# A change to a kernel

A Trainium2 kernel in raw Bass. Each change is traced through the code before it is run; then its result is given, and at the end why.

## The inputs

From the reference program:

~~~python
D_MODEL = 1024
BATCH = 1
SEQ = 512
DEPTH = 1
MEM_LEN = 256
ATT_W = D_MODEL // 2
ATT_HD = 64
ATT_HEADS = ATT_W // ATT_HD
DILATED = ((128, 1), (512, 4), (2048, 16))
BLK = 128
ML_W = D_MODEL // 2
ML_HEADS = 4
ML_HD = ML_W // ML_HEADS
CHUNK = 128
CONV_K = 4
MIX_W = ATT_W + ML_W
SPLITS = [ATT_W, 2 * ATT_W, 3 * ATT_W, 3 * ATT_W + 2 * ML_W, 3 * ATT_W + 3 * ML_W, 3 * ATT_W + 4 * ML_W]
W_IN = 3 * ATT_W + 4 * ML_W + 2 * ML_HEADS
XA_HEADS = 4
XA_HD = D_MODEL // XA_HEADS
D_FF = ((8 * D_MODEL // 3 + 255) // 256) * 256
REL_BUCKETS = 32
REL_MAX_DIST = 2048
ALPHA = (2 * DEPTH) ** 0.25
BETA = (8 * DEPTH) ** -0.25
LN_EPS = 1e-5
NEG = -1e30
kernel_name = 'hymba_dilated_mlstm_macaron_deepnorm'
_drawn_inputs = setup_inputs
def setup_inputs(seed: int = 0) -> dict:
    key = jax.random.key(seed)
    ks = jax.random.split(key, 20)
    f32 = jnp.float32
    nrm = lambda k, shape, scale: jax.random.normal(k, shape, f32) * scale
    return {
        'x': nrm(ks[0], (BATCH, SEQ, D_MODEL), 1.0),
        'mem': nrm(ks[1], (BATCH, MEM_LEN, D_MODEL), 1.0),
        'rel_bias': nrm(ks[2], (REL_BUCKETS, ATT_HEADS), 0.1),
        'ln_g': 1.0 + nrm(ks[3], (DEPTH, 4, D_MODEL), 0.02),
        'ln_b': nrm(ks[4], (DEPTH, 4, D_MODEL), 0.02),
        'ffn_w_gate': nrm(ks[5], (DEPTH, 2, D_MODEL, D_FF), D_MODEL ** -0.5),
        'ffn_w_up': nrm(ks[6], (DEPTH, 2, D_MODEL, D_FF), D_MODEL ** -0.5),
        'ffn_w_down': nrm(ks[7], (DEPTH, 2, D_FF, D_MODEL), BETA * D_FF ** -0.5),
        'w_in': nrm(ks[8], (DEPTH, D_MODEL, W_IN), D_MODEL ** -0.5),
        'conv_w': nrm(ks[9], (DEPTH, CONV_K, 2 * ML_W), CONV_K ** -0.5),
        'conv_b': nrm(ks[10], (DEPTH, 2 * ML_W), 0.02),
        'ig_bias': nrm(ks[11], (DEPTH, ML_HEADS), 0.1),
        'fg_bias': jnp.linspace(3.0, 6.0, ML_HEADS, dtype=f32)[None] + nrm(ks[12], (DEPTH, ML_HEADS), 0.1),
        'ml_norm_g': 1.0 + nrm(ks[13], (DEPTH, ML_W), 0.02),
        'w_out': nrm(ks[14], (DEPTH, MIX_W, D_MODEL), BETA * MIX_W ** -0.5),
        'xq_w': nrm(ks[15], (DEPTH, D_MODEL, D_MODEL), D_MODEL ** -0.5),
        'xkv_w': nrm(ks[16], (DEPTH, D_MODEL, 2 * D_MODEL), D_MODEL ** -0.5),
        'xo_w': nrm(ks[17], (DEPTH, D_MODEL, D_MODEL), BETA * D_MODEL ** -0.5),
    }
def setup_inputs(seed=0):
    import zlib
    import numpy as np
    out = dict(_drawn_inputs(seed))
    spreads = {}
    factors = {'rel_bias': 8.0, 'conv_b': 8.0, 'ig_bias': 8.0, 'ml_norm_g': 8.0}
    for name, (base, spread) in spreads.items():
        noise = np.random.default_rng([zlib.crc32(name.encode()), seed]).standard_normal(out[name].shape)
        drawn = base * np.exp(spread * noise) if base else spread * noise
        out[name] = __import__('jax').numpy.asarray(drawn.astype(out[name].dtype))
    for name, factor in factors.items():
        out[name] = (out[name] * factor).astype(out[name].dtype)
    return out
~~~

## The kernel

This version passes the check below. Parts that the changes do not touch are left out, as marked.

~~~python
import math
from contextlib import ExitStack
import concourse.bass as bass
from concourse import mybir
F32 = mybir.dt.float32
F32R = mybir.dt.float32r
ALU = mybir.AluOpType
ACT = mybir.ActivationFunctionType
AXX = mybir.AxisListType.X
P = 128
LN_EPS = 1e-5
ALPHA = 2 ** 0.25
# ... lines 13 to 23 left out
        self.eng, self.sem, self.base, self.k = eng, sem, 0, 0
# ... lines 25 to 36 left out
def macaron_layer(nc, x, mem_cols, ln_g, ln_b, units, gate_cols, ig_bias, fg_bias, ml_g,
                  bias_by_key, lnm, conv_cols, g_rows, out):
    S, D = x.shape[1], x.shape[2]
    KT = D // P
    NB = S // P
    MB = mem_cols.shape[2] // P
    FT = FFN_TILES
    AH = bias_by_key.shape[0]
    AW = D // 2
    HD = AW // AH
    PAIRS = AH // 2
# ... lines 48 to 53 left out
    NA = AH * NB
    NX = XH * NB
    assert (S, D, MB, MW // MH, KT, HD, CK) == (512, 1024, 2, P, 8, 64, 4)
    assert FT % 3 == 1 and (FT - TAIL) % SPL == 0 and SPL == 2 * RAW
    U_F1 = KT - 4
    U_VA = U_F1 + 3 * FT
    U_QK = U_VA + 4
    U_C0 = U_QK + 2 * PAIRS
# ... lines 62 to 68 left out
    U_XQ = U_XV + KT
    U_XO = U_XQ + KT
    U_F2 = U_XO + KT
    U_END = U_F2 + 3 * FT
    U_FFN = [U_F1, U_F2]
    assert units.shape[0] == U_END and U_END % SPL == 0
    SPLIT_STEPS = [9, 10, 12, 13]
    DOWN = [(U_F1 + 2 * FT, FT, 0), (U_WO, KT, FT), (U_XO, KT, FT + KT), (U_F2 + 2 * FT, FT, FT + 2 * KT)]
    U_CONV = [U_C0, U_C0 + 1, U_C1, U_C1 + 1, U_C2, U_C2 + 1, U_C2 + 2, U_C2 + 3]
    G_QK = NB
    G_C0 = G_QK + 2 * PAIRS
    G_VM = G_C0 + 2
    G_C1 = G_VM + NB
# ... lines 82 to 87 stand in the diff
        start = -(-nc.sbuf_base // 64) * 64
        size = (nc.sbuf_usable_end - start) // 64 * 64 - 64
        ctx.enter_context(nc.sbuf_tensor("slab", [P, (size + start - nc.sbuf_base) // 4], F32))
        cursor = [start]
        def at(name, shape, offset, dt=F32):
            return nc.alloc_sbuf_tensor_at(name, shape, dt, offset=offset)
        def sb(name, shape, dt=F32):
            n = 4
            for s in shape[1:]:
                n *= s
            t = at(name, shape, cursor[0], dt)
            cursor[0] += -(-n // 32) * 32
            assert cursor[0] <= start + size, "SBUF is full"
# ... lines 101 to 110 left out
        nmax = sb("nmax", [P, NA])
        rsum = sb("rsum", [P, NA])
        rinv = sb("rinv", [P, NA])
# ... lines 114 to 130 left out
        hs_at = cursor[0]
        hhi = [at(f"hhi{s}", [P, S], hs_at + s * 4 * KB, F32R) for s in range(SPL)]
        hlo = [at(f"hlo{s}", [P, S], hs_at + s * 4 * KB + 2 * KB, F32R) for s in range(SPL)]
        wg_raw = at("wg_raw", [P, KT, GW], hs_at + 12 * KB)
        va = at("va", [P, NB, AW], hs_at)
        memn = at("memn", [P, KT, MB * P], hs_at)
        gsp = at("gsp", [P, MH, S], hs_at + 8 * KB)
        gdiag = at("gdiag", [P, MH * NB, P], hs_at + 16 * KB)
        wb = [at(f"wb{s}", [P, S], hs_at + (8 + 2 * s) * KB) for s in range(2)]
        lg = [at(f"lg{s}", [P, S], hs_at + (18 + 2 * s) * KB) for s in range(3)]
        cursor[0] += 24 * KB
        ar = cursor[0]
        XTF = [0, ar + 121 * KB // 2]
        xth = [at("xth0", [P, KT, S], ar, F32R), at("xth1", [P, KT, S], ar + 32 * KB, F32R),
               at("xth2", [P, KT, S], ar, F32R), at("xth3", [P, KT, S], XTF[1], F32R)]
        xtl = [at("xtl0", [P, KT, S], ar + 16 * KB, F32R), at("xtl1", [P, KT, S], ar + 48 * KB, F32R),
               at("xtl2", [P, KT, S], ar + 16 * KB, F32R), at("xtl3", [P, KT, S], XTF[1] + 16 * KB, F32R)]
        hb = [at("h0", [P, FT * S], ar + 32 * KB), at("h1", [P, FT * S], ar)]
        eg = [[at(f"eg0_{s}", [P, S], ar + (76 + 2 * s) * KB) for s in range(3)],
              [at(f"eg1_{s}", [P, S], ar + (44 + 2 * s) * KB) for s in range(3)]]
# ... lines 151 to 156 stand in the diff
        ew = [at(f"ew{s}", [P, S], ar + (78 + 2 * s) * KB) for s in range(2)]
        vx = at("vx", [P, NB, MH, P + 1], ar + 82 * KB)
        grow = at("grow", [MH, S], ar + 82 * KB + NB * MH * (P + 1) * 4)
        wg_hi = at("wg_hi", [P, KT, GW], ar + 82 * KB + NB * MH * (P + 1) * 4, F32R)
        wg_lo = at("wg_lo", [P, KT, GW], ar + 82 * KB + NB * MH * (P + 1) * 4 + KT * GW * 4, F32R)
        mth = at("mth", [P, KT, MB * P], ar + 32 * KB, F32R)
        mtl = at("mtl", [P, KT, MB * P], ar + 40 * KB, F32R)
        km = at("km", [P, KT, MB * P], ar + 48 * KB)
        xpt = [at(f"xpt{s}", [P, MB, S], ar + (56 + 4 * s) * KB) for s in range(2)]
        xp = [at(f"xp{s}", [P, MB * P], ar + (64 + s) * KB) for s in range(3)]
        vmem = at("vmem", [P, MB, D], ar + 72 * KB)
        qx = [at(f"qx{s}", [P, S], ar + (80 + 2 * s) * KB) for s in range(4)]
        squares = [at(f"squares{n}", [P, D], ar + (64 if n < 2 else 32) * KB) for n in range(4)]
        centered = [at(f"centered{n}", [P, D], ar + (68 if n < 2 else 36) * KB) for n in range(4)]
        cursor[0] += 185 * KB // 2
        assert cursor[0] <= start + size, (cursor[0], start + size)
        ps = [ctx.enter_context(nc.psum_tensor(f"ps{b}", [P, 512], F32)) for b in range(8)]
        def sem(name):
            return ctx.enter_context(nc.semaphore(name))
# ... lines 176 to 183 left out
        pool_ok = sem("pool_ok")
# ... lines 185 to 187 left out
        unit_used = sem("unit_used")
        hhi_done = sem("hhi_done")
        hlo_done = sem("hlo_done")
        wg_hi_done = sem("wg_hi_done")
        wg_done = sem("wg_done")
        eg_ready = sem("eg_ready")
        h_done = sem("h_done")
        grp_done = sem("grp_done")
        acc_done = sem("acc_done")
        mean_done = sem("mean_done")
        rstd_done = sem("rstd_done")
        ln_done = sem("ln_done")
        out_ready = sem("out_ready")
        xtr_done = sem("xtr_done")
# ... lines 202 to 207 stand in the diff
        fabs_done = sem("fabs_done")
        flog_done = sem("flog_done")
        rows_done = sem("rows_done")
        g_out = sem("g_out")
        gsp_in = sem("gsp_in")
        gcol_ready = sem("gcol_ready")
        acol_done = sem("acol_done")
        emin_done = sem("emin_done")
        lg_ready = sem("lg_ready")
        lg_done = sem("lg_done")
        nmax_done = sem("nmax_done")
        p_done = sem("p_done")
# ... lines 220 to 254 left out
        def _(sp):
# ... lines 256 to 265 left out
            for b in range(NB):
                for h in range(2):
                    c = slice(h * 512, h * 512 + 512)
# ... lines 269 to 272 left out
        def _(pool):
            nc.gpsimd.memset(ident[:, :], 0.0).then_inc(pool_step, 1)
            pool.wait_ge(pool_step, 1)
            nc.gpsimd.affine_select(out=ident[:, :], in_=ident[:, :], compare_op=ALU.not_equal, fill=1.0,
                                    base=0, pattern=[[-1, P]], channel_multiplier=1).then_inc(pool_ok, 1)
            nc.gpsimd.memset(vx[:, :, :, :], 1.0).then_inc(pool_ok, 1)
            pool.wait_ge(lo_done, KT - 2)
            pool.dma_start(wg_raw[:, :, :], gate_cols).then_inc(small_in, 16)
            pool.dma_start(ccol[:, :], conv_cols).then_inc(small_in, 16)
            pool.dma_start(lnm_sb[:, :], lnm).then_inc(small_in, 16)
            pool.dma_start(gbias[:, 0:1], ig_bias.rearrange("a h -> h a")).then_inc(small_in, 16)
            pool.dma_start(gbias[:, 1:2], fg_bias.rearrange("a h -> h a")).then_inc(small_in, 16)
            pool.dma_start(mlg[:, :], ml_g[0].partition_broadcast(P)).then_inc(small_in, 16)
            def load_gb(n):
                pool.dma_start(gb[:, 0, :], ln_g[0, n].partition_broadcast(P)).then_inc(gb_in, 16)
                pool.dma_start(gb[:, 1, :], ln_b[0, n].partition_broadcast(P)).then_inc(gb_in, 16)
            load_gb(0)
            for b in range(NB):
# ... lines 291 to 296 stand in the diff
                pool.dma_start(wb[h % 2][:, :], bias_by_key[h]).then_inc(wb_in[h % 2], 16)
            def bias_masked(h):
                pool.wait_ge(wb_in[h % 2], 16 * (h // 2 + 1))
                nc.gpsimd.tensor_tensor(wb[h % 2][:, :], wb[h % 2][:, :], lnm_sb[:, :], ALU.add).then_inc(wb_ready, 1)
            bias_in(0)
            bias_in(1)
            bias_masked(0)
            bias_masked(1)
            pool.wait_ge(rows_done, 1)
            pool.dma_start(g_rows, grow[:, :]).then_inc(g_out, 16)
            for h in range(2, AH):
                bias_in(h)
                bias_masked(h)
            pool.wait_ge(g_out, 16)
            pool.wait_ge(lg_done, NA)
            pool.dma_start(gsp[:, :, :], g_rows.partition_broadcast(P)).then_inc(gsp_in, 16)
            pool.wait_ge(gsp_in, 16)
            pool.wait_ge(tr_done, NA)
# ... lines 315 to 317 left out
            pool.wait_ge(pv_done, NA)
# ... lines 319 to 325 left out
        def _(pe):
            mm = nc.tensor.matmul
            def need(u, i=None):
                pe.wait_ge(lo_done, lin(u + 1, SPL, i))
            def three(dst, lh, ll, rh, rl, start, stop):
                mm(dst, lh, rh, start=start, stop=False)
                mm(dst, lh, rl, start=False, stop=False)
                return mm(dst, ll, rh, start=False, stop=stop)
            def cols_part(u, dst, xh, xl, k0, k1, rows=slice(None), used=True):
                s = u % SPL
                for k in range(k0, k1):
                    last = three(dst, whi[s][:, k * P:(k + 1) * P], wlo[s][:, k * P:(k + 1) * P],
                                 xh[:, k, rows], xl[:, k, rows], k == 0, k == KT - 1)
                if k1 == KT and used:
                    last.then_inc(unit_used, 1)
# ... lines 341 to 346 left out
            def ffn_up(n):
# ... lines 348 to 356 left out
                if n == 0:
                    for k in range(KT):
                        need(k)
                        for u in range(4):
                            cols = slice(u * P, (u + 1) * P)
                            last = three(ps[u][:, :], whi[k % SPL][:, cols], wlo[k % SPL][:, cols],
                                         xh[:, k, :], xl[:, k, :], k == 0, k == KT - 1)
                        last.then_inc(unit_used, 1)
                else:
                    for half in range(2):
                        pe.wait_ge(xlo_done, NB * 2 + 2 * half + 2)
                        rows = slice(half * 256, half * 256 + 256)
                        for u in range(4):
                            if half == 0:
                                need(u0 + u)
                            cols_part(u0 + u, ps[u][:, rows], xh, xl, 0, KT, rows, half == 1)
                            if half == 0 and u in (1, 2):
# ... lines 374 to 379 left out
            def product(n, k, b, start, stop, halves=(0, 1)):
                u0, nk, h0 = DOWN[n]
                u, s = u0 + k, (h0 + k) % SPL
                for half in halves:
                    c = slice(half * 512, half * 512 + 512)
                    last = three(ps[2 * b + half][:, :], hhi[s][:, b * P:(b + 1) * P],
# ... lines 386 to 391 left out
            def open_block(n, b, k0=0, k1=TAIL, used=False):
                for k in range(k0, k1):
# ... lines 394 to 396 left out
                    if used:
                        last.then_inc(unit_used, 1)
            def down(n, order, first):
                nk = DOWN[n][1]
                def k_tile(k, i=None):
# ... lines 402 to 407 left out
                    last.then_inc(unit_used, 1)
# ... lines 409 to 418 left out
                for b in range(NB):
                    for half in range(2):
                        end = b == NB - 1 and half == 1
                        for k in range(nk - TAIL, nk):
                            if b == 0 and half == 0:
                                need_both(n, k)
                            last = product(n, k, b, False, k == nk - 1, (half,))
                            if end:
                                last.then_inc(unit_used, 1)
# ... lines 428 to 431 left out
            def rows_block(u0, b, dst, xh, xl):
                for t in range(4):
# ... lines 434 to 441 left out
                    if b == NB - 1:
                        last.then_inc(unit_used, 1)
                if b < NB - 1:
                    last.then_inc(grp_done, 1)
            def warm(count):
                for _ in range(count):
                    mm(ps[7][:, 0:P], ident[:, :], ident[:, :], start=True, stop=True)
            pe.wait_ge(pool_ok, 1)
            warm(14)
            ffn_up(0)
            down(0, (3, 1, 2, 0), lambda b: pe.wait_ge(h_done, {3: 1, 1: FT - 2, 2: FT - 1, 0: FT}[b]))
            xh, xl = xth[1], xtl[1]
            for b in range(NB):
                if b in (1, 2):
                    transpose_rows(1, b + 1)
                pe.wait_ge(xlo_done, b + 1)
                rows_block(U_VA, b, ps[2 * b][:, :], xh, xl)
            pe.wait_ge(wg_done, 1)
# ... lines 460 to 469 stand in the diff
            def gate_columns():
                pe.wait_ge(rows_done, 1)
                for c in range(NB):
                    nc.tensor.transpose(ps[5][:, c * MH:(c + 1) * MH], r_a[:, c * P:(c + 1) * P], ident[0:MH, 0:MH])
                    last = nc.tensor.transpose(ps[5][:, 16 + c * MH:16 + (c + 1) * MH], r_f[:, c * P:(c + 1) * P],
                                               ident[0:MH, 0:MH])
# ... lines 476 to 491 stand in the diff
                    pe.wait_ge(pt_done, n - 1)
                if n >= 11 and n % 8 == 3:
                    pe.wait_ge(mt_ev, (n - 11) // 8 + 1)
                for j in range(n % NB + 1):
                    last = nc.tensor.transpose(ps[2 + n % 2][:, j * P:(j + 1) * P],
                                               lg[n % 3][:, j * P:(j + 1) * P], ident[:, :])
                last.then_inc(tr_done, 1)
            def values(n):
                h, i = divmod(n, NB)
                pe.wait_ge(pt_done, n + 1)
                if n == 1:
                    pe.wait_ge(acol_done, 1)
# ... lines 504 to 506 left out
                for j in range(i + 1):
                    last = mm(ps[4 + n % 2][:, 0:HD], pt[n % PTS][:, j * P:(j + 1) * P],
                              va[:, j, h * HD:(h + 1) * HD], start=j == 0, stop=j == i)
                last.then_inc(pv_done, 1)
            def transpose_o(t):
                if t < PAIRS:
                    pe.wait_ge(o_done, 2 * NB * (t + 1))
                    pe.wait_ge(pt_done, min(8 * t + 10, NA))
                else:
                    pe.wait_ge(hn_done, t - PAIRS + 1)
                if t:
                    pe.wait_ge(mt_ev, t)
                o = ob[t % 2 if t < PAIRS else t - PAIRS]
# ... lines 520 to 522 left out
            def attention(n):
                if 2 <= n < NA + 2:
                    transpose_p(n - 2)
                if n < NA and n % 8:
                    logits(n)
                if 3 <= n < NA + 3:
                    values(n - 3)
                if n < NA and n % 8 == 0:
                    logits(n)
            for n in range(NA):
                q = 2 + n // 4
                quarter = (U_QK + q, G_QK + q, 2 * (n % 4), 2 * (n % 4) + 2)
                if n % 8 == 0:
                    project(*quarter)
                attention(n)
                if n % 8 == 4 and n >= 12:
                    transpose_o((n - 12) // 8)
                if n == 2:
                    gate_columns()
# ... lines 542 to 548 stand in the diff
                rows_group(U_VM, G_VM, b)
            transpose_o(PAIRS - 1)
            rows_group(U_VM, G_VM, 3)
            def kq(h, j):
                s = NB * h + j
                if j == 0:
                    pe.wait_ge(conv_out, 2 * h + 2)
                if s < 2:
                    pe.wait_ge(lg_done, NA)
                else:
                    pe.wait_ge(st_done, s - 1)
                mm(ps[j % 2][:, 0:S - j * P], qk[(2 * h + 1) % 4][:, j * P:(j + 1) * P],
                   qk[(2 * h) % 4][:, j * P:S], start=True, stop=True).then_inc(kq_done, 1)
# ... lines 562 to 568 stand in the diff
                    pe.wait_ge(fin1_done, h)
                for i in range(NB):
                    c = 256 * (i % 2)
                    for j in range(i + 1):
                        slot = (NA + NB * h + j) % PTS
                        last = mm(ps[4 + i // 2][:, c:c + P + 1], pt[slot][:, (i - j) * P:(i - j + 1) * P],
                                  vx[:, j, h, :], start=j == 0, stop=j == i)
                last.then_inc(mpv_done, 1)
# ... lines 577 to 583 stand in the diff
                cols_part(U_XK + t, ps[6 + t % 2][:, 0:MB * P], mth, mtl, 0, KT)
            for h in range(MH):
                kq(h, 0)
                kq(h, 1)
                if h == 0:
                    project(U_C1, G_C1)
                elif h == 1:
                    project(U_C2, G_C2)
                elif h == 3:
                    mem_key(2)
                kq(h, 2)
                kq(h, 3)
                if h == 0:
                    project(U_C1 + 1, G_C1 + 1)
                    rows_group(U_OM, G_OM, 0)
                elif h == 1:
                    project(U_C2 + 1, G_C2 + 1)
                elif h == 3:
                    mem_key(3)
                numerators(h)
                if h == 0:
                    for b in range(1, NB):
                        rows_group(U_OM, G_OM, b)
                elif h == 1:
                    project(U_C2 + 2, G_C2 + 2)
                    project(U_C2 + 3, G_C2 + 3)
                elif h == 2:
# ... lines 611 to 613 left out
            for h in range(MH - 1):
                mem_key(5 + h)
                transpose_o(PAIRS + h)
            def first(b):
                if b == 3:
                    pe.wait_ge(xk_ev, KT)
                elif b == 0:
                    pe.wait_ge(st_done, NB * MH)
                elif b == 2:
# ... lines 623 to 628 left out
            for k in range(KT):
# ... lines 630 to 633 left out
                for b in range(MB):
                    for half in range(2):
                        c = slice(half * 512, half * 512 + 512)
                        last = three(ps[2 * b + half][:, :], mth[:, k, b * P:(b + 1) * P],
                                     mtl[:, k, b * P:(b + 1) * P], whi[u % SPL][:, c], wlo[u % SPL][:, c],
                                     k == 0, k == KT - 1)
                last.then_inc(unit_used, 1)
# ... lines 641 to 649 left out
            for n in range(NX + 4):
# ... lines 651 to 661 left out
                elif n == NX - NB:
# ... lines 663 to 665 left out
                if n < NX:
                    h, i = divmod(n, NB)
# ... lines 668 to 673 left out
                    for c in range(2):
                        last = mm(ps[n % 2][:, 0:MB * P], qx[(2 * h + c) % 4][:, i * P:(i + 1) * P],
                                  km[:, 2 * h + c, :], start=c == 0, stop=c == 1)
                    last.then_inc(xl_ready, 1)
                if n >= 6 and (n - 6) % NB < 2:
                    h, c = divmod(n - 6, NB)
# ... lines 680 to 683 left out
                    for b in range(MB):
                        last = mm(ps[4 + c][:, :], vmem[:, b, (2 * h + c) * P:(2 * h + c + 1) * P],
# ... lines 686 to 690 left out
                elif n < NX:
# ... lines 692 to 695 left out
                elif n == NX:
                    pe.wait_ge(xe_done, NX)
                    open_block(2, 0, 0, 2)
                elif n == NX + 1:
# ... lines 700 to 704 left out
        def _(act):
            step = Steps(act, a_step)
            def fn(*a, **k):
                return nc.scalar.activation(*a, **k)
            def split(c, i=None):
# ... lines 710 to 712 left out
                if i is not None or c >= SPL:
                    act.wait_ge(unit_used, lin(c - SPL + 1, SPL, i))
                fn(whi[c % SPL][:, :], raw[c % RAW][:, :], ACT.Copy).then_inc(hi_done, 1)
            def split_act(n, k, src, i=None):
                u0, nk, h0 = DOWN[n]
                if i is not None or k >= SPL:
                    act.wait_ge(unit_used, lin(u0 + k - SPL + 1, SPL, i))
                fn(hhi[(h0 + k) % SPL][:, :], src, ACT.Copy).then_inc(hhi_done, 1)
            def x_hi(n, b):
                act.wait_ge(xtr_done, NB * (n - 1) + b + 1)
                for h in range(2):
                    fn(xth[n][:, 4 * h:4 * h + 4, b * P:(b + 1) * P],
                       ps[2 * b + h][:, :].rearrange("p (k c) -> p k c", k=4), ACT.Copy).then_inc(xhi_done, 1)
            def inv_std(n, b):
                act.wait_ge(mean_done, NB * n + b + 1)
                step.link(fn(squares[n][:, :], xn[:, b, :], ACT.Square, bias=nmean[:, b:b + 1],
                             accum_out=sqsum[:, b:b + 1]))
                step.link(fn(rstd[:, b:b + 1], sqsum[:, b:b + 1], ACT.Ln, scale=1.0 / D, bias=eps_col[:, 0:1]))
                fn(rstd[:, b:b + 1], rstd[:, b:b + 1], ACT.Exp, scale=-0.5).then_inc(rstd_done, 1)
# ... lines 732 to 741 left out
            def ffn_up(n):
                u0 = U_FFN[n]
                act.preload_act_table_set("exp_and_others")
                def tile(f, i=None):
                    split(u0 + 2 * f + AHEAD, i)
                    act.wait_ge(unit_used, lin(u0 + 2 * f + 1, SPL, i) if n or f >= 2 or i is not None else KT)
                    if i is not None or n or f >= 3:
                        act.wait_ge(h_done, lin(FT * n + f - 2, 3, i))
                    fn(eg[n][f % 3][:, :], ps[2 * (f % 3)][:, :], ACT.Tanh, scale=0.5).then_inc(eg_ready, 1)
# ... lines 751 to 753 left out
                if n == 0:
                    act.wait_ge(small_in, 16 * SMALL)
                    fn(wg_hi[:, :, :], wg_raw[:, :, :], ACT.Copy).then_inc(wg_hi_done, 1)
# ... lines 757 to 795 left out
            def split_opening(k):
                act.wait_ge(raw_in[k % RAW], 16 * (k // RAW + 1))
                fn(xth[0][:, k, :], raw[k % RAW][:, 0:S], ACT.Copy).then_inc(xhi_done, 1)
                if k >= SPL:
                    act.wait_ge(unit_used, k - SPL + 1)
                fn(whi[k % SPL][:, 0:512], raw[k % RAW][:, S:], ACT.Copy).then_inc(hi_done, 1)
# ... lines 802 to 805 left out
            def evacuate(g, dst, ready, value, func=ACT.Copy, scale=1.0, bank=None):
                act.wait_ge(ready, value)
                src = ps[6 + g % 2 if bank is None else bank][:, :]
                if len(dst.shape) == 3:
                    src = src.rearrange("p (h c) -> p h c", h=dst.shape[1])
                fn(dst, src, func, scale=scale).then_inc(pj_ev, 1)
            def va_block(b):
                ready = (grp_done, b + 1) if b < 3 else (unit_used, U_VA + 4)
                evacuate(b, va[:, b, :], *ready, bank=2 * b)
            split(U_VA + 4)
            va_block(0)
            split(U_VA + 5)
            va_block(1)
            x_hi(1, 3)
            va_block(2)
            split(U_VA + 6)
            split(U_VA + 7)
# ... lines 823 to 830 stand in the diff
                evacuate(G_CONV[t], craw[t % 2][:, CK - 1:], unit_used, U_CONV[t] + 1)
            def conv_tanh(t):
# ... lines 833 to 844 stand in the diff
                act.wait_ge(acol_done, 1)
                fn(emin[:, :, :], ps[5][:, 16:32].rearrange("p (b c) -> p b c", b=NB), ACT.Exp)\
                    .then_inc(emin_done, 1)
            def probs(n):
                w = (n % NB + 1) * P
                act.wait_ge(nmax_done, n + 1)
                fn(lg[n % 3][:, 0:w], lg[n % 3][:, 0:w], ACT.Exp, bias=nmax[:, n:n + 1],
                   accum_out=rsum[:, n:n + 1]).then_inc(p_done, 1)
            def p_copy(n):
                w = (n % NB + 1) * P
                act.wait_ge(tr_done, n + 1)
                if n >= PTS:
                    act.wait_ge(pv_done, n - PTS + 1)
                fn(pt[n % PTS][:, 0:w], ps[2 + n % 2][:, 0:w], ACT.Copy).then_inc(pt_done, 1)
            def mt_copy(t):
# ... lines 860 to 873 stand in the diff
                if n == 2:
                    exp_min()
                if n % 4 == 2:
                    split(U_QK + 2 + n // 4 + AHEAD)
            conv_tanh(0)
            conv_tile(1)
            p_copy(NA - 2)
            split(U_VM + 4)
            def vm_block(b):
                ready = (grp_done, 3 + b + 1) if b < 3 else (unit_used, U_VM + 4)
                evacuate(G_VM + b, vx[:, b, :, 0:P], *ready)
            def om_block(b):
                ready = (grp_done, 6 + b + 1) if b < 3 else (unit_used, U_OM + 4)
                evacuate(G_OM + b, om[:, b, :], *ready, func=ACT.Tanh, scale=0.5)
            act.wait_ge(pool_ok, 2)
            vm_block(0)
            p_copy(NA - 1)
# ... lines 891 to 894 left out
            mt_copy(PAIRS - 1)
# ... lines 896 to 898 left out
            def weights(h, j):
# ... lines 900 to 906 left out
                last = fn(ew[j % 2][:, 0:P], gdiag[:, s, :], ACT.Exp, scale=-1.0, bias=acol[:, j, h:h + 1])
                if j < NB - 1:
                    last = fn(ew[j % 2][:, P:S - j * P], gsp[:, h, (j + 1) * P:S], ACT.Exp, scale=-1.0,
                              bias=acol[:, j, h:h + 1])
                last.then_inc(e_done, 1)
            def head_std(h0, h1):
                act.wait_ge(hvar_done, h1)
                step.link(fn(hrs[:, h0:h1, :], hmv[:, h0:h1, :, 1], ACT.Ln, bias=eps_col[:, 0:1]))
                fn(hrs[:, h0:h1, :], hrs[:, h0:h1, :], ACT.Exp, scale=-0.5).then_inc(hr_done, 1)
            def mem_hi(b):
                act.wait_ge(mem_in, 16)
                fn(mth[:, 4 * b:4 * b + 4, :], memn[:, 4 * b:4 * b + 4, :], ACT.Copy).then_inc(mhi_done, 1)
            def key_tile(t):
                act.wait_ge(unit_used, U_XK + t + 1)
                fn(km[:, t, :], ps[6 + t % 2][:, 0:MB * P], ACT.Copy).then_inc(xk_ev, 1)
# ... lines 922 to 924 left out
            conv_tile(2)
# ... lines 926 to 928 left out
            conv_tile(3)
# ... lines 930 to 942 left out
            conv_tile(4)
# ... lines 944 to 947 left out
            conv_tile(5)
            conv_tanh(5)
            split(U_C2 + 2 + AHEAD)
            conv_tile(6)
            split(U_C2 + 3 + AHEAD)
            conv_tile(7)
# ... lines 954 to 977 left out
            for h in range(MH - 1):
                split(U_XK + 5 + h + AHEAD)
                key_tile(5 + h)
                mt_copy(PAIRS + h)
# ... lines 982 to 990 left out
            act.wait_ge(unit_used, U_XV + KT)
            for b in range(MB):
                for h in range(2):
                    fn(vmem[:, b, h * 512:(h + 1) * 512], ps[2 * b + h][:, :], ACT.Copy).then_inc(xv_ev, 1)
            def query(t):
                act.wait_ge(unit_used, U_XQ + t + 1)
                fn(qx[t % 4][:, :], ps[6 + t % 2][:, :], ACT.Copy, scale=XSCALE).then_inc(xq_ev, 1)
# ... lines 998 to 1001 left out
            for n in range(NX + 5):
                if n % 2 == 0 and 2 <= n <= 12:
                    query(1 + n // 2)
                if 2 <= n < NX + 2:
                    h, i = divmod(n - 2, NB)
# ... lines 1007 to 1009 left out
                    fn(xpt[h % 2][:, :, i * P:(i + 1) * P],
                       ps[2 + n % 2][:, 0:MB * P].rearrange("p (b c) -> p b c", b=MB), ACT.Copy).then_inc(xt_ev, 1)
                if n < NX:
# ... lines 1013 to 1015 left out
                    fn(xp[n % 3][:, :], ps[n % 2][:, 0:MB * P], ACT.Exp, bias=nmax[:, n:n + 1],
# ... lines 1017 to 1019 left out
                if n >= 7 and (n - 7) % NB < 2:
                    h, c = divmod(n - 7, NB)
                    t = 2 * h + c
                    act.wait_ge(xo_ready, t + 1)
                    fn(mt[2][:, t * S:(t + 1) * S], ps[4 + c][:, :], ACT.Copy).then_inc(mt_ev, 1)
# ... lines 1025 to 1031 left out
        def _(dve):
            v = nc.vector
            step = Steps(dve, v_step)
            def split(c, i=None):
# ... lines 1036 to 1038 left out
                v.tensor_tensor(wlo[c % SPL][:, :], raw[c % RAW][:, :], whi[c % SPL][:, :].bitcast(F32),
                                ALU.subtract).then_inc(lo_done, 1)
            def split_act(n, k, src, i=None):
# ... lines 1042 to 1044 left out
                v.tensor_tensor(hlo[s][:, :], src, hhi[s][:, :].bitcast(F32), ALU.subtract).then_inc(hlo_done, 1)
            def x_lo(n, b):
                for h in range(2):
                    dve.wait_ge(xhi_done, KT + 2 * (NB * (n - 1) + b) + h + 1)
                    blk = (slice(None), slice(4 * h, 4 * h + 4), slice(b * P, (b + 1) * P))
                    last = v.tensor_tensor(xtl[n][blk], ps[2 * b + h][:, :].rearrange("p (k c) -> p k c", k=4),
                                           xth[n][blk].bitcast(F32), ALU.subtract)
                last.then_inc(xlo_done, 1)
            def norm(n, b):
                for h in range(2):
                    if b < NB - 1 or h == 0:
                        dve.wait_ge(acc_done, (2 * NB - 1) * n + 2 * b + h + 1)
                    else:
                        dve.wait_ge(unit_used, DOWN[n][0] + DOWN[n][1])
                    if n == 0 and h == 0:
                        dve.wait_ge(x_in[b], 16)
                    half = xn[:, b, h * 512:(h + 1) * 512]
                    step.inc(v.scalar_tensor_tensor(out=half, in0=half, scalar=ALPHA, in1=ps[2 * b + h][:, :],
# ... lines 1063 to 1074 left out
                else:
                    for h in range(2):
                        c = slice(h * 512, h * 512 + 512)
# ... lines 1078 to 1084 left out
            def ffn_up(n):
                u0 = U_FFN[n]
                def tile(f, i=None):
# ... lines 1088 to 1093 left out
                    dve.wait_ge(unit_used, lin(u0 + 2 * f + 2, SPL, i) if n or f or i is not None else KT)
# ... lines 1095 to 1099 left out
                if n == 0:
                    dve.wait_ge(wg_hi_done, 1)
                    v.tensor_tensor(wg_lo[:, :, :], wg_raw[:, :, :], wg_hi[:, :, :].bitcast(F32), ALU.subtract)\
# ... lines 1103 to 1142 left out
                    x_lo(n + 1, 2)
            step.link(v.memset(eps_col[:, :], LN_EPS))
            for k in range(KT):
                dve.wait_ge(xhi_done, k + 1)
                v.tensor_tensor(xtl[0][:, k, :], raw[k % RAW][:, 0:S], xth[0][:, k, :].bitcast(F32), ALU.subtract)
                dve.wait_ge(hi_done, k + 1)
                v.tensor_tensor(wlo[k % SPL][:, 0:512], raw[k % RAW][:, S:], whi[k % SPL][:, 0:512].bitcast(F32),
                                ALU.subtract).then_inc(lo_done, 1)
            ffn_up(0)
            ffn_down(0)
            split(U_VA + 4)
            split(U_VA + 5)
# ... lines 1155 to 1160 stand in the diff
            split(U_QK + 4)
            dve.wait_ge(f_ready, 1)
            step.link(v.tensor_scalar(r_f[:, :], r_f[:, :], gbias[:, 1:2], None, ALU.add))
# ... lines 1164 to 1169 stand in the diff
            step.link(v.tensor_tensor_scan(r_sum[:, :], r_one[:, :], r_f[:, :], 0.0, ALU.mult, ALU.add))
            dve.wait_ge(ig_done, 1)
            step.link(v.tensor_tensor(r_a[:, :], r_ig[:, :], r_sum[:, :], ALU.subtract))
            step.link(v.tensor_tensor_scan(grow[:, :], r_a[:, :], r_a[:, :], 0.0, ALU.max, ALU.max))
# ... lines 1174 to 1179 stand in the diff
                dve.wait_ge(lg_ready, n + 1)
                if i == 0:
                    dve.wait_ge(wb_ready, h + 1)
                if n >= 3:
                    dve.wait_ge(tr_done, n - 2)
                v.scalar_tensor_tensor(out=lg[n % 3][:, 0:w], in0=ps[n % 2][:, 0:w], scalar=HD ** -0.5,
                                       in1=wb[h % 2][:, S - w:S], op0=ALU.mult, op1=ALU.add).then_inc(lg_done, 1)
                dve.wait_ge(lg_done, n + 1)
                v.tensor_reduce(nmax[:, n:n + 1], lg[n % 3][:, 0:w], AXX, ALU.max, negate=True).then_inc(nmax_done, 1)
            def divide(n):
                h, i = divmod(n, NB)
                p = h // 2
                dve.wait_ge(pv_done, n + 1)
                if n % 8 == 0 and p >= 2:
                    dve.wait_ge(ot_done, p - 1)
                step.link(v.reciprocal(rinv[:, n:n + 1], rsum[:, n:n + 1]))
                v.tensor_scalar(ob[p % 2][:, i, (h % 2) * HD:(h % 2 + 1) * HD], ps[4 + n % 2][:, 0:HD],
                                rinv[:, n:n + 1], None, ALU.mult).then_inc(o_done, 1)
# ... lines 1198 to 1204 stand in the diff
                    last = v.scalar_tensor_tensor(out=y[:, :], in0=r[:, j:j + S], scalar=ccol[:, KT * j + c:KT * j + c + 1],
                                                  in1=y[:, :], op0=ALU.mult, op1=ALU.add)
                    if j < CK - 1:
                        step.link(last)
                last.then_inc(conv_y, 1)
            def silu(t):
                y, e = cy[t % 2], craw[t % 2][:, CK - 1:]
                dve.wait_ge(conv_tanh_done, t + 1)
                if t >= 4:
                    dve.wait_ge(kq_done, NB * (t // 2 - 1))
# ... lines 1215 to 1221 stand in the diff
                    dve.wait_ge(gcol_ready, 1)
                    v.tensor_copy(acol[:, :, :], ps[5][:, 0:16].rearrange("p (b c) -> p b c", b=NB))\
                        .then_inc(acol_done, 1)
                if n % 4 == 2:
                    split(U_QK + 2 + n // 4 + AHEAD)
                if n == 29:
                    conv(0)
            divide(NA - 3)
            silu(0)
            conv(1)
            split(U_VM + 4)
            divide(NA - 2)
            split(U_VM + 5)
            divide(NA - 1)
            silu(1)
# ... lines 1237 to 1243 stand in the diff
                w = S - j * P
                dve.wait_ge(kq_done, s + 1)
                dve.wait_ge(e_done, s + 1)
                if s < PTS:
                    dve.wait_ge(pv_done, NA + s - PTS + 1)
                else:
                    dve.wait_ge(mpv_done, (s - PTS) // NB + 1)
                v.scalar_tensor_tensor(out=pt[(NA + s) % PTS][:, 0:w], in0=ps[j % 2][:, 0:w], scalar=float(P) ** -0.5 / 4,
                                       in1=ew[j % 2][:, 0:w], op0=ALU.mult, op1=ALU.mult).then_inc(st_done, 1)
            def gated(h):
                dve.wait_ge(mpv_done, h + 1)
                if h == 0:
                    dve.wait_ge(emin_done, 1)
                    dve.wait_ge(om_done, NB)
                if h >= 2:
                    dve.wait_ge(unit_used, U_XK)
# ... lines 1260 to 1288 left out
            def head_norm(h):
# ... lines 1290 to 1292 left out
                for i in range(NB):
                    step.inc(v.tensor_scalar(o[:, i, :], o[:, i, :], hmv[:, h, i, 0:1], hrs[:, h, i:i + 1],
                                             ALU.subtract, ALU.mult))
# ... lines 1296 to 1298 left out
            def mem_lo(b):
                dve.wait_ge(mhi_done, b + 1)
                rows = slice(4 * b, 4 * b + 4)
                v.tensor_tensor(mtl[:, rows, :], memn[:, rows, :], mth[:, rows, :].bitcast(F32), ALU.subtract)\
# ... lines 1303 to 1408 left out
def kernel(**inputs):
# ... lines 1410 to 1425 left out
    def rows(m):
        return [m[k * P:(k + 1) * P, :] for k in range(m.shape[0] // P)]
    def ffn(n, first):
        g, u, d = a['ffn_w_gate'][0, n], a['ffn_w_up'][0, n], a['ffn_w_down'][0, n]
        return [cols(m, f) for f in range(first, g.shape[1] // P) for m in (g, u)] + rows(d)
# ... lines 1431 to 1440 left out
    units += [cols(xkv, t) for t in range(dim // P)] + rows(a['w_out'][0]) + rows(xkv[:, dim:])
    units += [cols(a['xq_w'][0], t) for t in range(dim // P)] + rows(a['xo_w'][0]) + ffn(1, 0)
# ... lines 1443 to 1462 left out
~~~

## The check

Each version is built for the chip and then run in the instruction-level simulator with its race detector on. The run must end, and the outputs must be finite and agree with the reference within bounds. A version can fail by a data race, a semaphore race, a deadlock, NaN or inf, wrong values, a read of memory that it has not written, or a refusal by the build. The simulator fills memory that was never written with NaN and refuses most reads of bytes that still belong to an earlier tile. The race detector takes semaphore waits and drains, with what follows from them, as order. Queue order serves between TensorE's matmuls and transposes, except in the row-tile case below; on another engine it does not order a compute instruction's write after an earlier compute instruction's read, whatever the distance. It also counts as data races, when nothing orders them, two engines on one PSUM bank and 32-partition quadrant, reads included; two matmuls from different row tiles of one tiling mode into one bank and quadrant; and two Pool instructions in which different Q7 cores both read or both write the same 16 partitions, the cores being counted from each operand's start partition. A wait on an engine's compute instruction covers its earlier compute instructions. Most reads of SBUF or PSUM bytes last written under another tensor's name are refused, padding included.

## Change 1, to the kernel above

~~~diff
--- before.py
+++ after.py
@@ -82,6 +82,8 @@
     G_OM = G_C1 + 2
     G_C2 = G_OM + NB
     G_CONV = [G_C0, G_C0 + 1, G_C1, G_C1 + 1, G_C2, G_C2 + 1, G_C2 + 2, G_C2 + 3]
+    def evacuated(g):
+        return g + 1 if g < G_QK else g + 1 - 2 * PAIRS
     ctx = ExitStack()
     with ctx:
         KB = 1024
@@ -151,6 +153,11 @@
         mt = [None, at("mt1", [P, KT * S], ar), at("mt2", [P, KT * S], ar + 32 * KB)]
         r_ig, r_f, r_a, r_e, r_one, r_sum = (at(f"gate_row{s}", [MH, S], ar + (2 + 2 * s) * KB) for s in range(6))
         qk = [at(f"qk{s}", [P, S], ar + (16 + 2 * s) * KB) for s in range(4)]
+        heads_at = [[ar + (24 + 2 * t) * KB for t in range(4)] + [ar + 78 * KB, ar + 80 * KB],
+                    [ar + (16 + 2 * t) * KB for t in range(4)] + [hs_at + 12 * KB, hs_at + 14 * KB]]
+        qs = [[at(f"qs{s}_{e}", [P, S], heads_at[s][e], F32R) for e in range(2)] for s in range(2)]
+        kh = [[at(f"kh{s}_{e}", [P, S], heads_at[s][2 + e], F32R) for e in range(2)] for s in range(2)]
+        kl = [[at(f"kl{s}_{e}", [P, S], heads_at[s][4 + e], F32R) for e in range(2)] for s in range(2)]
         om = at("om", [P, NB, MW], ar + 24 * KB)
         pt = [at(f"pt{s}", [P, S], ar + (64 + 2 * s) * KB) for s in range(PTS)]
         ob = [at(f"ob{s}", [P, NB, P], ar + (74 + 2 * s if s < 2 else 52 + 2 * s) * KB) for s in range(MH)]
@@ -202,6 +209,9 @@
         xhi_done = sem("xhi_done")
         xlo_done = sem("xlo_done")
         pj_ev = sem("pj_ev")
+        head_hi_done = sem("head_hi_done")
+        head_lo_done = sem("head_lo_done")
+        kl_zeroed = sem("kl_zeroed")
         grow_ready = sem("grow_ready")
         f_ready = sem("f_ready")
         ig_done = sem("ig_done")
@@ -291,6 +301,12 @@
                 pool.dma_start(xn[:, b, :], x[0, b * P:(b + 1) * P, :]).then_inc(x_in[b], 16)
             pool.wait_ge(small_in, 16 * SMALL)
             pool.wait_ge(unit_used, U_VA)
+            pool.wait_ge(pool_ok, 2)
+            for s in range(2):
+                for e in range(2):
+                    other = slice(HD - e * HD, P - e * HD)
+                    nc.gpsimd.memset(kl[s][e][other, :].bitcast(F32), 0.0).then_inc(kl_zeroed, 1)
+                    pool.wait_ge(kl_zeroed, 2 * s + e + 1)
             def bias_in(h):
                 if h >= 2:
                     pool.wait_ge(lg_done, NB * (h - 1))
@@ -460,10 +476,19 @@
             for k in range(KT):
                 last = three(ps[1][0:GW, :], wg_hi[:, k, :], wg_lo[:, k, :], xh[:, k, :], xl[:, k, :], k == 0, k == KT - 1)
             last.then_inc(grow_ready, 1)
+            def bank_free(g):
+                p, t = divmod(g - 2 - G_QK, 2)
+                if g < G_QK + 2:
+                    pe.wait_ge(pj_ev, NB)
+                elif p < PAIRS:
+                    pe.wait_ge(head_hi_done, 6 * p + (2, 6)[t])
+                    pe.wait_ge(head_lo_done, 4 * p + (2, 4)[t])
+                else:
+                    pe.wait_ge(pj_ev, evacuated(g - 2))
             def project(u, g, k0=0, k1=KT):
                 if k0 == 0:
                     need(u)
-                    pe.wait_ge(pj_ev, g if g == G_QK else g - 1)
+                    bank_free(g)
                 cols_part(u, ps[6 + g % 2][:, :], xh, xl, k0, k1)
             project(U_QK, G_QK)
             project(U_QK + 1, G_QK + 1)
@@ -476,16 +501,20 @@
                 last.then_inc(gcol_ready, 1)
             def logits(n):
                 h, i = divmod(n, NB)
-                p = h // 2
-                if n % (2 * NB) == 0:
-                    pe.wait_ge(pj_ev, G_QK + 2 * p + 2)
+                p, e = divmod(h, 2)
+                if i == 0:
+                    pe.wait_ge(head_hi_done, 6 * p + 4 + 2 * e)
+                    pe.wait_ge(head_lo_done, 4 * p + 3 + e)
+                if n == 0:
+                    pe.wait_ge(kl_zeroed, 4)
                 if n == 1:
                     pe.wait_ge(ig_done, 1)
                 if n >= 2:
                     pe.wait_ge(lg_done, n - 1)
-                rows = slice((h % 2) * HD, (h % 2) * HD + HD)
-                mm(ps[n % 2][:, 0:(i + 1) * P], qk[(2 * p) % 4][rows, i * P:(i + 1) * P],
-                   qk[(2 * p + 1) % 4][rows, 0:(i + 1) * P], start=True, stop=True).then_inc(lg_ready, 1)
+                w = (i + 1) * P
+                q = qs[p % 2][e][:, i * P:w]
+                mm(ps[n % 2][:, 0:w], q, kh[p % 2][e][:, 0:w], start=True, stop=False)
+                mm(ps[n % 2][:, 0:w], q, kl[p % 2][e][:, 0:w], start=False, stop=True).then_inc(lg_ready, 1)
             def transpose_p(n):
                 pe.wait_ge(p_done, n + 1)
                 if n >= 2:
@@ -542,7 +571,7 @@
                 if n % 8:
                     project(*quarter)
             def rows_group(u0, g, b):
-                pe.wait_ge(pj_ev, g + b - 1)
+                bank_free(g + b)
                 rows_block(u0, b, ps[6 + (g + b) % 2][:, :], xh, xl)
             for b in range(3):
                 attention(NA + b)
@@ -562,7 +591,7 @@
             def numerators(h):
                 pe.wait_ge(st_done, NB * (h + 1))
                 if h == 0:
-                    pe.wait_ge(pj_ev, G_VM + NB)
+                    pe.wait_ge(pj_ev, evacuated(G_VM + NB - 1))
                     pe.wait_ge(pool_ok, 2)
                     pe.wait_ge(o_done, NA)
                 else:
@@ -577,7 +606,7 @@
             def mem_key(t):
                 if t == 0:
                     pe.wait_ge(mlo_done, 2)
-                    pe.wait_ge(pj_ev, G_C2 + 4)
+                    pe.wait_ge(pj_ev, evacuated(G_C2 + 3))
                 elif t >= 2:
                     pe.wait_ge(xk_ev, t - 1)
                 need(U_XK + t)
@@ -823,8 +852,16 @@
             va_block(3)
             act.wait_ge(grow_ready, 1)
             fn(r_f[:, :], ps[1][32:GW, :], ACT.Copy).then_inc(f_ready, 1)
-            def qk_tile(t):
-                evacuate(G_QK + t, qk[t % 4][:, :], unit_used, U_QK + t + 1)
+            def half(e):
+                return slice(e * HD, e * HD + HD)
+            def q_hi(p):
+                act.wait_ge(unit_used, U_QK + 2 * p + 1)
+                for e in range(2):
+                    fn(qs[p % 2][e][half(e), :], ps[6 + G_QK % 2][half(e), :], ACT.Copy).then_inc(head_hi_done, 1)
+            def k_hi(p, e):
+                act.wait_ge(unit_used, U_QK + 2 * p + 2)
+                for d in (e, 1 - e):
+                    fn(kh[p % 2][e][half(d), :], ps[7 - G_QK % 2][half(e), :], ACT.Copy).then_inc(head_hi_done, 1)
             def conv_tile(t):
                 if t >= 2:
                     act.wait_ge(conv_out, t - 1)
@@ -833,12 +870,13 @@
                 act.wait_ge(conv_y, t + 1)
                 fn(craw[t % 2][:, CK - 1:], cy[t % 2][:, :], ACT.Tanh, scale=0.5).then_inc(conv_tanh_done, 1)
             split(U_QK + 4)
-            qk_tile(0)
+            q_hi(0)
             act.wait_ge(fabs_done, 1)
             step.link(fn(r_e[:, :], r_e[:, :], ACT.Exp, scale=-1.0))
             fn(r_e[:, :], r_e[:, :], ACT.Ln, bias=1.0).then_inc(flog_done, 1)
             split(U_QK + 5)
-            qk_tile(1)
+            k_hi(0, 0)
+            k_hi(0, 1)
             act.preload_act_table_set("exp_and_others")
             def exp_min():
                 act.wait_ge(gcol_ready, 1)
@@ -860,14 +898,16 @@
                 act.wait_ge(ot_done, t + 1)
                 fn(mt[1][:, t * S:(t + 1) * S], ps[3][:, :], ACT.Copy).then_inc(mt_ev, 1)
             for n in range(NA):
-                if n % 4 == 0:
-                    t = 1 + n // 4
-                    if 2 <= t < 2 * PAIRS:
-                        qk_tile(t)
-                    elif t >= 2:
-                        conv_tile(t - 2 * PAIRS)
+                if n % 8 == 4 and n < NA - 4:
+                    q_hi(n // 8 + 1)
+                elif n % 8 == 0 and n:
+                    k_hi(n // 8, 0)
+                elif n == NA - 4:
+                    conv_tile(0)
                 if n >= 2:
                     p_copy(n - 2)
+                if n % 8 == 1 and n > 1:
+                    k_hi(n // 8, 1)
                 if n % 8 == 4 and n >= 12:
                     mt_copy((n - 12) // 8)
                 probs(n)
@@ -1155,6 +1195,17 @@
             x_lo(1, 3)
             split(U_VA + 6)
             split(U_VA + 7)
+            def half(e):
+                return slice(e * HD, e * HD + HD)
+            def q_lo(p):
+                for e in range(2):
+                    dve.wait_ge(head_hi_done, 6 * p + 1 + e)
+                    v.tensor_tensor(qs[p % 2][e][half(1 - e), :], ps[6 + G_QK % 2][half(e), :],
+                                    qs[p % 2][e][half(e), :].bitcast(F32), ALU.subtract).then_inc(head_lo_done, 1)
+            def k_lo(p, e):
+                dve.wait_ge(head_hi_done, 6 * p + 4 + 2 * e)
+                v.tensor_tensor(kl[p % 2][e][half(e), :], ps[7 - G_QK % 2][half(e), :],
+                                kh[p % 2][e][half(e), :].bitcast(F32), ALU.subtract).then_inc(head_lo_done, 1)
             for s in range(2):
                 step.link(v.memset(craw[s][:, 0:CK - 1], 0.0))
             step.link(v.memset(r_one[:, :], 1.0))
@@ -1164,6 +1215,7 @@
             v.scalar_tensor_tensor(out=r_e[:, :], in0=r_f[:, :], scalar=-1.0, in1=r_f[:, :],
                                    op0=ALU.mult, op1=ALU.max).then_inc(fabs_done, 1)
             v.tensor_scalar(r_ig[:, :], ps[1][0:MH, :], gbias[:, 0:1], None, ALU.add).then_inc(ig_done, 1)
+            q_lo(0)
             dve.wait_ge(flog_done, 1)
             step.link(v.scalar_tensor_tensor(out=r_f[:, :], in0=r_f[:, :], scalar=0.0, in1=r_e[:, :],
                                              op0=ALU.min, op1=ALU.subtract))
@@ -1174,6 +1226,8 @@
             v.scalar_tensor_tensor(out=r_f[:, :], in0=r_sum[:, :], scalar=-1.0, in1=grow[:, :],
                                    op0=ALU.mult, op1=ALU.subtract).then_inc(rows_done, 1)
             split(U_QK + 5)
+            k_lo(0, 0)
+            k_lo(0, 1)
             def logits(n):
                 h, i = divmod(n, NB)
                 w = (i + 1) * P
@@ -1198,7 +1252,7 @@
             def conv(t):
                 c = t // 2 + MH * (t % 2)
                 y, r = cy[t % 2], craw[t % 2]
-                dve.wait_ge(pj_ev, G_CONV[t] + 1)
+                dve.wait_ge(pj_ev, evacuated(G_CONV[t]))
                 step.link(v.tensor_scalar(y[:, :], r[:, 0:S], ccol[:, c:c + 1],
                                           ccol[:, CK * KT + c:CK * KT + c + 1], ALU.mult, ALU.add))
                 for j in range(1, CK):
@@ -1215,7 +1269,13 @@
                 v.scalar_tensor_tensor(out=qk[t % 4][:, :], in0=e, scalar=1.0, in1=y[:, :],
                                        op0=ALU.add, op1=ALU.mult).then_inc(conv_out, 1)
             for n in range(NA):
+                if n % 8 == 0 and n:
+                    k_lo(n // 8, 0)
                 logits(n)
+                if n % 8 == 1 and n > 1:
+                    k_lo(n // 8, 1)
+                elif n % 8 == 4 and n < NA - 4:
+                    q_lo(n // 8 + 1)
                 if n >= 3:
                     divide(n - 3)
                 if n == 2:
@@ -1237,7 +1297,7 @@
             split(U_VM + 6)
             split(U_VM + 7)
             def sigmoid_om(b):
-                dve.wait_ge(pj_ev, G_OM + b + 1)
+                dve.wait_ge(pj_ev, evacuated(G_OM + b))
                 v.tensor_scalar(om[:, b, :], om[:, b, :], 1.0, 0.5, ALU.add, ALU.mult).then_inc(om_done, 1)
             def weigh(h, j):
                 s = NB * h + j
~~~

### Trace

1. The hunks in order.
- `evacuated(g)` renumbers `pj_ev`.
- New F32R tiles `qs`, `kh`, `kl`, each [128, 512].
- Semaphores `head_hi_done`, `head_lo_done`, `kl_zeroed`.
- Pool: four memsets on halves of `kl`.
- PE: `bank_free`, used by `project` and `rows_group`; `logits` becomes two F32R matmuls over 128 rows into `ps[n % 2]`; renumbered waits in `numerators`, `mem_key`.
- ACT: `qk_tile` becomes `q_hi`, `k_hi`, reading `ps[6]`, `ps[7]`; new loop schedule.
- DVE: `q_lo`, `k_lo` and their schedule; renumbered waits in `conv`, `sigmoid_om`.

2. Constants. AW = 512, HD = 64, AH = 8, PAIRS = 4, NA = 32, G_QK = 4, G_C0 = 12, G_VM = 14. Tile g lands in `ps[6 + g % 2]`: q in `ps[6]`, k in `ps[7]`. `pj_ev` takes 4 from `va_block`; `conv_tile(0)` makes 5 = `evacuated(12)`; `evacuated(17)` = 10 counts 4 + 2 + 4 evacuations. The renumbering agrees with the removal of eight increments.

3. Addresses, KB from `ar`. Set 0: `qs` 24, 26; `kh` 28, 30; `kl` 78, 80. Set 1: `qs` 16, 18; `kh` 20, 22; `kl` at `hs_at` + 12, + 14. No cursor grows.
- 16 to 32 was `xtl[0]`, dead once `unit_used` passes U_VA.
- 78, 80 overlap `eg[0][1]`, `eg[0][2]`; `hs_at` + 12 overlaps `hhi3`, `hlo3`, `wg_raw`. The memsets stand behind `pool.wait_ge(unit_used, U_VA)`, which follows the last down product, itself behind `h_done` and the split of the activations. The readers of `wg_raw` come before `ffn_down` on ACT and DVE, whose later increments PE waits on.
- `wb` ends at `hs_at` + 12, `lg` starts at + 18: disjoint from set 1 `kl`.

4. Is every byte read by `logits` written under its own name? `qs[s][e]`: `half(e)` by `q_hi`, `half(1 - e)` by `q_lo`. `kh[s][e]`: both halves, `for d in (e, 1 - e)`. `kl[s][e]`: `half(e)` by `k_lo`; `other` is 64:128 for e = 0 and 0:64 for e = 1, the complement, waited by `kl_zeroed` ≥ 4 at n = 0. Each memset waits for its predecessor, and the first for `pool_ok` ≥ 2. All 128 rows have writers.

5. Values. First matmul: q_hi·k_hi + q_lo·k_hi. Second: q_hi·k_lo + q_lo·0. This is the three-term split. `start=True` on the first clears the bank's bits, and the second adds on the same columns.

6. Counts. Per pair `head_hi_done` gains 2 + 2 + 2, in ACT order q_hi, k_hi(·,0), k_hi(·,1); `head_lo_done` gains 2 + 1 + 1. `logits` at p = 0, e = 0 waits 4 and 3; e = 1 waits 6 and 4; at p = 3, e = 1 it waits 24 and 16, the totals. Each semaphore has one incrementing engine, so every value names one instruction. `bank_free(6)`: p = 0, t = 0, waits 2 and 2; `bank_free(7)` 6 and 4; `bank_free(13)` 24 and 16; `bank_free(14)` waits `pj_ev` ≥ 5.

7. ACT against DVE on `ps[6]`. `q_lo` e = 0 waits `head_hi_done` ≥ 6p + 1 and reads partitions 0:64 while the second copy of `q_hi` reads 64:128. The Trainium skill (PSUM — Partial Sum Buffer) states that collisions go by bank and 32-partition quadrant, reads included, and that different quadrants of one bank run clean. These differ; e = 1 waits 6p + 2. In SBUF the two touch `qs[·][0]` and `qs[·][1]`.

8. `ps[7]`. `k_lo(p, 0)` waits 6p + 4, after both ACT reads of 0:64; `k_hi(p, 1)` reads 64:128; `k_lo(p, 1)` waits 6p + 6. No shared quadrant overlaps in time.

9. Deadlock, around n = 8. PE projects tile q = 2 + n // 4 in quarters; tile 3 (k of pair 1) ends at n = 7. At n = 8 PE first runs `project`, `bank_free(8)`: `head_hi_done` ≥ 8, `head_lo_done` ≥ 6, from `q_hi(1)` at ACT n = 4 and `q_lo(1)` at DVE n = 4. Tile 2 ended at PE n = 3. `logits(8)` needs 10 and 7: `k_hi(1, 0)` opens ACT n = 8, after `probs(7)`; `k_lo(1, 0)` opens DVE n = 8, after `divide(4)`, whose `values(4)` ran at PE n = 7. `values(5)` needs `p_copy(5)` at ACT n = 7. At n = 12, `logits(12)` and `bank_free(9)` need 12 and 8, given at n = 9. At n = 4, `bank_free(7)` needs `k_lo(0, 1)`, before the DVE loop and after `rows_done`. No cycle forms. At n = 28, `bank_free(13)` is met at n = 25.

10. Reuse of a set. `q_hi(2)` at ACT n = 12 overwrites set 0, last read by `logits(7)`; it waits `unit_used` for tile 4, ended at PE n = 11, later on the PE queue. The Trainium skill (TensorE: Matmul & The Clock Gate) states that matmuls complete in program order. `k_hi(2, ·)` waits for tile 5, n = 15. `q_lo`, `k_lo` follow through `head_hi_done`. Pair 3 on set 1 follows the same pattern, last reader `logits(15)`, tile 6 ending at n = 19.

11. Later tenants. `silu(0)` writes `qk[0]` over `qs1_0`, on DVE after `logits(31)` waited `lg_ready` ≥ 32. `om` at 24 to 32 is written after PE groups far later than `logits(23)`. `ew` at 78, 80 is written in `weights`, whose waits are left out; ACT by then has passed `p_copy(NA - 1)`, behind `tr_done` ≥ 32. `gsp` spans `hs_at` + 8 to 16, over set 1 `kl`; its DMA waits `lg_done` ≥ NA. `qk` keeps `silu` as writer for `kq`.

12. Removed waits. `pj_ev` ≥ G_QK + 2p + 2 is replaced by the head counts; `conv_tile(0)` still runs at n = 28 behind U_C0 + 1, ended at PE n = 27.

13. Operand legality. `q_lo` has one PSUM input, one SBUF input, both starting at `half(e)`, output in the other half. The Trainium skill (VectorE: DVE Perf Modes) names the refusal for SBUF inputs with differing start partitions; only one input is SBUF here, and the inputs start together. Its model of held instructions treats output and input start quadrants separately. `k_hi` shifts 64 partitions on ACT; the passing line `fn(r_f[:, :], ps[1][32:GW, :], ...)` shifts 32 to 0 on four rows, and for 64 rows the Trainium skill does not say. The memset writes F32R tiles through `.bitcast(F32)` for a float32r matmul; whether the build wants a rounded producer is not stated either. Both stay open, with no printed line showing a refusal.

14. Weighing. Counts, banks, names and reuse all close on printed waits. The open risks are build acceptance of the bitcast memset and the 64-partition shifts, then accuracy, which the three-term split guards. The riskiest new access is `q_lo` reading `ps[6]` beside ACT, closed by `dve.wait_ge(head_hi_done, 6 * p + 1 + e)` with disjoint quadrants. The forecast is a pass, with a build refusal as the likeliest alternative.

Verdict before the run: it passes the check (chance of passing: 66 in 100).

### Result

The version passed the check. It also gave the right result on a Trainium2 chip.

## Why change 1 passed

A near version failed with a data race:

~~~text
PsumBankConflict: PSUM bank conflict (core 0): DVE READ(ps7) and the earlier Activation READ(ps7) both use PSUM bank 7, partitions 0-31, and nothing orders them: the earlier instruction is Activation instruction #164 and engine DVE is only synchronized with Activation instructions through #163.
Prior Instruction I-4992 : ACT Activation out=[dt.float32r@kh0_0_143_set+32768:[[512, 64], [1, 512]]] in=[dt.float32@ps7_set:[[512, 64], [1, 512]], 0, 1, 0] func=ActivationFunctionType.Copy  update:S[head_hi_done]++1
[cut]
~~~

From that version to this one:

~~~diff
--- before.py
+++ after.py
@@ -159,5 +159,4 @@
         kh = [[at(f"kh{s}_{e}", [P, S], heads_at[s][2 + e], F32R) for e in range(2)] for s in range(2)]
         kl = [[at(f"kl{s}_{e}", [P, S], heads_at[s][4 + e], F32R) for e in range(2)] for s in range(2)]
-        kl_zero = [[at(f"kl_zero{s}_{e}", [P, S], heads_at[s][4 + e]) for e in range(2)] for s in range(2)]
         om = at("om", [P, NB, MW], ar + 24 * KB)
         pt = [at(f"pt{s}", [P, S], ar + (64 + 2 * s) * KB) for s in range(PTS)]
@@ -307,5 +306,5 @@
                 for e in range(2):
                     other = slice(HD - e * HD, P - e * HD)
-                    nc.gpsimd.memset(kl_zero[s][e][other, :], 0.0).then_inc(kl_zeroed, 1)
+                    nc.gpsimd.memset(kl[s][e][other, :].bitcast(F32), 0.0).then_inc(kl_zeroed, 1)
                     pool.wait_ge(kl_zeroed, 2 * s + e + 1)
             def bias_in(h):
@@ -1205,5 +1204,5 @@
                                     qs[p % 2][e][half(e), :].bitcast(F32), ALU.subtract).then_inc(head_lo_done, 1)
             def k_lo(p, e):
-                dve.wait_ge(head_hi_done, 6 * p + 3 + 2 * e)
+                dve.wait_ge(head_hi_done, 6 * p + 4 + 2 * e)
                 v.tensor_tensor(kl[p % 2][e][half(e), :], ps[7 - G_QK % 2][half(e), :],
                                 kh[p % 2][e][half(e), :].bitcast(F32), ALU.subtract).then_inc(head_lo_done, 1)
~~~

The tightest place is `ps[7]`, read by both ACT and DVE. `k_hi(p, e)` reads `half(e)` twice, once per `d in (e, 1 - e)`, and `k_lo(p, e)` reads the same partitions. After the two copies of `q_hi(0)`, the copies of `k_hi(0, 0)` bring `head_hi_done` to 3 and 4.

The rule comes from the Trainium skill (PSUM — Partial Sum Buffer): two engines on one bank and 32-partition quadrant collide, reads against reads included, and colliding readers mostly get wrong data. The message applies the same rule.

The near version waited `6 * p + 3 + 2 * e`, which is 3 at p = 0, e = 0. That covers the only SBUF half that `k_lo` subtracts, `kh[p % 2][e][half(e), :]`, but not the second copy. The message names an Activation Copy from `ps7` into `kh0_0` at offset 32768 = 64 × 512 elements, the d = 1 copy, and says that DVE is synchronized through #163 only, not #164. The DVE reader is cut from the message. It is `k_lo(0, 0)`, the first DVE read of bank 7 after those copies, whose wait of 3 ends at the first of them; that wait is the only differing line that orders a DVE read of `ps[7]`. The line `dve.wait_ge(head_hi_done, 6 * p + 4 + 2 * e)` waits past both copies. What ACT may still run beside it, `k_hi(p, 1)`, reads partitions 64:128, other quadrants. The near version on a chip: not run.

The trace in hindsight. Step 8 decided it: the wait 6p + 4 lies after both ACT reads of partitions 0:64 of `ps[7]`, and 6p + 6 after both reads of 64:128. Step 14 ranked `q_lo` on `ps[6]` as the riskiest access; the near version broke on `k_lo` and `ps[7]`. The result settles step 13: the build accepted the bitcast memset and the 64-partition shifts, and the chip gave right values. Step 11 on `ew` and step 3 on the down products rested on left-out lines; step 2 counted 4 + 2 + 4 evacuations, some of whose calls stand in left-out lines.

To carry over. When a change lets ACT and DVE both read one PSUM bank, count the second engine's wait past every read that the first engine makes of that bank and quadrant, not only past the copy whose SBUF output it consumes.
